# A change to a kernel

A Trainium2 kernel in Tile for eight cores. Each change is traced through the code before it is run; then its result is given, and at the end why.

## The inputs

From the reference program:

~~~python
D_MODEL = 1024
BATCH = 1
SEQ = 512
DEPTH = 2
CHUNK = 64
QBLOCK = 128
HEAD_DIM = 64
HEADS_A = 8
HEADS_B = 8
WIDTH_A = HEADS_A * HEAD_DIM
WIDTH_B = HEADS_B * HEAD_DIM
D_MIX = WIDTH_A + WIDTH_B
IDX_HEADS = 8
IDX_DIM = 64
TOPK_MAX = 256
N_BUCKETS = 32
MAX_DISTANCE = 128
ALPHA = (2.0 * DEPTH) ** 0.25
DN_BETA = (8.0 * DEPTH) ** -0.25
LN_EPS = 1e-5
SPLIT_SIZES = (WIDTH_A, WIDTH_A, WIDTH_A, WIDTH_A,
               WIDTH_B, WIDTH_B, WIDTH_B, WIDTH_B,
               IDX_HEADS * IDX_DIM, IDX_DIM, IDX_HEADS)
N_IN = int(sum(SPLIT_SIZES))
SPLIT_POINTS = tuple(int(v) for v in np.cumsum(SPLIT_SIZES)[:-1])
V_COLS = ((2 * WIDTH_A, 3 * WIDTH_A), (4 * WIDTH_A + 2 * WIDTH_B, 4 * WIDTH_A + 3 * WIDTH_B))
kernel_name = "hybrid_stickbreak_dsa_deepnorm"
_drawn_inputs = setup_float32
def setup_float32(seed: int = 0) -> dict:
    key = jax.random.key(0)
    k_x, k_in, k_out, k_g, k_b, k_rb = jax.random.split(key, 6)
    x = jax.random.normal(k_x, (BATCH, SEQ, D_MODEL), jnp.float32)
    col_scale = np.ones((N_IN,), np.float32)
    for lo, hi in V_COLS:
        col_scale[lo:hi] = DN_BETA
    w_in = (jax.random.normal(k_in, (DEPTH, D_MODEL, N_IN), jnp.float32)
            * (D_MODEL ** -0.5) * jnp.asarray(col_scale))
    w_out = jax.random.normal(k_out, (DEPTH, D_MIX, D_MODEL), jnp.float32) * (D_MIX ** -0.5) * DN_BETA
    ln_g = 1.0 + 0.02 * jax.random.normal(k_g, (DEPTH, D_MODEL), jnp.float32)
    ln_b = 0.02 * jax.random.normal(k_b, (DEPTH, D_MODEL), jnp.float32)
    rel_bias = 0.5 * jax.random.normal(k_rb, (N_BUCKETS, HEADS_B), jnp.float32)
    return {"x": x, "w_in": w_in, "w_out": w_out, "ln_g": ln_g, "ln_b": ln_b,
            "rel_bias": rel_bias}
def setup_float32(seed=0):
    import zlib
    import numpy as np
    out = dict(_drawn_inputs(seed))
    spreads = {}
    factors = {'rel_bias': 6.778}
    for name, (base, spread) in spreads.items():
        noise = np.random.default_rng([zlib.crc32(name.encode()), seed]).standard_normal(out[name].shape)
        drawn = base * np.exp(spread * noise) if base else spread * noise
        out[name] = __import__('jax').numpy.asarray(drawn.astype(out[name].dtype))
    for name, factor in factors.items():
        out[name] = (out[name] * factor).astype(out[name].dtype)
    return out
def setup_inputs():
    return {k: jnp.asarray(v).astype(jnp.bfloat16) for k, v in setup_float32(0).items()}
~~~

## The kernel

This version passes the check below. Parts that the changes do not touch are left out, as marked.

~~~python
import math
import numpy as np
import ml_dtypes
import concourse.bass as bass
from concourse import mybir
BF = mybir.dt.bfloat16
F32 = mybir.dt.float32
ALU = mybir.AluOpType
AF = mybir.ActivationFunctionType
AX = mybir.AxisListType
ALPHA = (2.0 * 2) ** 0.25
NEG = -1.0e30
NCORE = 8
TOPK = 128
# ... lines 15 to 42 stand in the diff
def _bucket_ranges():
    return [8, 12, 16, 23, 32, 46, 64, 91]
def _bucket(rel):
    n = abs(rel)
    if n < 8:
        b = n
    else:
        b = 7 + sum(n >= e for e in _bucket_ranges())
    return b + (16 if rel > 0 else 0)
def _constants():
    p = np.arange(128)
    ident = np.eye(128)
    i2 = (p[:, None] % 64 == np.arange(64)[None, :]).astype(np.float32)
    tril = -(p[:, None] >= p[None, :]).astype(np.float32)
    nones = -np.ones((128, 128))
    smask = NEG * (p[:, None] >= p[None, :])
    cst = np.concatenate([ident, i2, -i2, tril, nones, smask], axis=1).astype(ml_dtypes.bfloat16)
    onehot = np.zeros((32, 1024), np.float32)
    for i in range(1023):
        onehot[_bucket(i - 511), i] = 1.0
    tie = (0x8D00 + np.arange(512)).astype(np.uint16).view(ml_dtypes.bfloat16)
    pen = np.empty((NCORE, 512), ml_dtypes.bfloat16)
    for c in range(NCORE):
# ... lines 66 to 84 stand in the diff
    x, w_in, w_out = ins["x"], ins["w_in"], ins["w_out"]
    ln_g, ln_b, rel_bias = ins["ln_g"], ins["ln_b"], ins["rel_bias"]
    out = outs[0]
    cst_np, onehot_np, pen_np = _constants()
    cst_d = nc.inline_tensor(cst_np, name="cst_const")
# ... lines 90 to 96 stand in the diff
    groups = [list(range(NCORE))]
    with tc.sbuf_pool(name="cp", bufs=1) as cp, tc.sbuf_pool(name="wp", bufs=1) as wp, \
            tc.sbuf_pool(name="sp", bufs=1) as sp, \
            tc.psum_pool(name="pp", bufs=1) as pp:
        def bank(i, shape, dtype, name):
            return pp.tile(shape, dtype, name=name, tag=f"bank{i}")
        nc.scalar.preload_act_table_set("natural_log_exp_and_others")
        xr = cp.tile([128, 512], BF, name="xr")
        for hf in range(2):
            (nc.sync if hf == 0 else nc.scalar).dma_start(
                out=xr[64 * hf:64 * hf + 64, :], in_=x[0, bass.ds(pid * 64, 64), 512 * hf:512 * hf + 512])
        idt = cp.tile([128, 256], BF, name="idt")
        nc.gpsimd.dma_start(out=idt[:], in_=cst_d[:, 0:256])
        ident, i2 = idt[:, 0:128], idt[:, 128:192]
        wix, wh, wo = [], [], []
        for l in range(2):
            wix.append(wp.tile([128, 8, 584], BF, name=f"wix{l}"))
            wh.append(wp.tile([128, 8, 4, 2, 64], BF, name=f"wh{l}"))
# ... lines 115 to 121 left out
        def load_idx(l):
            if l == 0:
                yield nc.sync.dma_start(out=wix[l][:, :, 512:584], in_=wv[l][:, :, 4608:4680])
                for h in range(2):
                    yield nc.sync.dma_start(out=wix[l][:, 4 * h:4 * h + 4, 0:512], in_=wv[l][:, 4 * h:4 * h + 4, 4096:4608])
            else:
                for h in range(4):
                    yield nc.sync.dma_start(out=wix[l][:, 2 * h:2 * h + 2, :], in_=wv[l][:, 2 * h:2 * h + 2, 4096:4680])
        def load_heads(l, which):
            for i in which:
                for ab in range(2):
                    yield nc.sync.dma_start(out=wh[l][:, :, i, ab, :],
                                            in_=wv[l][:, :, bass.ds(pid * 64 + (ab * 2048 + i * 512), 64)])
        def load_out(l):
            for k in (4, 5, 6, 7, 0, 1, 2, 3):
                yield nc.sync.dma_start(out=wo[l][:, k, :], in_=ov[l][:, k, :])
        list(load_idx(0))
        rb = cp.tile([32, 8], BF, name="rb")
        oh = cp.tile([32, 576], BF, name="oh")
        cst = cp.tile([128, cst_np.shape[1] - 256], BF, name="cst")
# ... lines 142 to 150 stand in the diff
            for t, src in ((grow[l], ln_g), (brow[l], ln_b)):
                for hf in range(2):
                    yield nc.sync.dma_start(out=t[64 * hf:64 * hf + 64, :],
                                            in_=src[l, 512 * hf:512 * hf + 512].partition_broadcast(64))
        def load_const(which):
            if which == 0:
# ... lines 157 to 163 stand in the diff
        def load_bias():
            src = bass.AP(tensor=scr[:, :].tensor, offset=0, ap=[[1, 64], [576, 8], [1, 512]])
            nc.sync.dma_start(out=kTa[0:64], in_=src)
        def later_loads(first, depth, *groups):
            paced = []
            for g in groups:
                for ld in g:
                    after(ld, paced[-depth] if len(paced) >= depth else first)
                    paced.append(ld)
        def after_bias(copies):
            nc.scalar.dma_start(out=scr[:, :], in_=copies[1][0])
            load_bias()
        after_step = {
            (0, "dsb"): after_bias,
            (0, "qg"): lambda ins: later_loads(ins, 4, load_norm(0), load_out(0)),
            (0, "oa"): lambda ins: later_loads(ins, 4, load_idx(1), load_heads(1, (1, 0))),
            (1, "qg"): lambda ins: later_loads(ins, 3, load_out(1), load_norm(1)),
        }
        qz = cp.tile([128, 512], BF, name="qz")
        nc.gpsimd.memset(qz[64:128], 0.0)
        warm = cp.tile([128, 512], BF, name="warm")
        nc.vector.memset(warm[:], 1.0)
        ones1 = cp.tile([1, 64], BF, name="ones1")
        nc.gpsimd.memset(ones1[:], 1.0)
        epst = cp.tile([128, 1], F32, name="epst")
        nc.gpsimd.memset(epst[:], 1e-5 / ALPHA ** 2)
        qbd = []
        for l in range(2):
            t = cp.tile([128, 4, 128], BF, name=f"qbd{l}")
            nc.gpsimd.memset(t[:], 0.0)
            qbd.append(t)
        lna = cp.tile([128, 1], F32, name="lna")
        nc.gpsimd.memset(lna[:], -math.log(ALPHA))
        def spare(l):
            return [b for b in range(1, 8) if l < 0 or b not in BANKS[l]["yr"]]
        def keep_warm(n, b):
            if n:
                t = bank(b, [128, 512], F32, "idle")
# ... lines 202 to 208 stand in the diff
        gBa = [cp.tile([128, 8, 64], BF, name=f"gBa{l}") for l in range(2)]
        mAa = [cp.tile([64, 8, 64], BF, name=f"mAa{l}") for l in range(2)]
# ... lines 211 to 225 stand in the diff
                def exchange(dst, src, full, sm):
                    inc = cc.remote_dma_broadcast_einops(dst, src, remote_sem=sm, rearrange="R P S F -> S P R F")
# ... lines 228 to 236 stand in the diff
                    for k in range(2):
                        nc.tensor.transpose(tp[:, k, :], hn[:, 256 * q + 128 * k:256 * q + 128 * k + 128], ident)
# ... lines 239 to 256 stand in the diff
                else:
                    later_loads(kio_copy, 4, load_heads(1, (3, 2)))
                psw = bank(free[3], [128, 8], F32, "psw")
                rows = [hTo[:, (k % 4) // 2, 2 * (k // 4) + k % 2, :] for k in range(8)]
                for k in range(8):
                    for hh in range(2):
                        nc.tensor.matmul(psw[64 * hh:64 * hh + 64, :], lhsT=rows[k], rhs=wix[l][:, k, 576:584],
                                         start=(k == 0), stop=(k == 7))
                psq = bank(free[0], [128, 4, 64], F32, "psq")
                for h in range(2):
                    for j in range(4):
                        for k in range(4 * h, 4 * h + 4):
                            nc.tensor.matmul(psq[:, j, :], lhsT=wix[l][:, k, 128 * j:128 * j + 128], rhs=rows[k],
                                             start=(j == 0 and k == 0), stop=(j == 3 and k == 7))
                    keep_warm(FILL[l][1][h], free[4])
                for hh in range(2):
                    s = slice(64 * hh, 64 * hh + 64)
                    nc.scalar.copy(qbd[l][s, :, s], psq[s, :, :])
                w4 = sp.tile([128, 4], BF, name="w4")
                for hh in range(2):
                    s = slice(64 * hh, 64 * hh + 64)
                    nc.vector.tensor_copy(w4[s, :], psw[s, hh::2])
                dg = sp.tile([128, 4, 64], BF, name="dg")
                nc.vector.tensor_tensor(out=dg[:], in0=i2.unsqueeze(1).to_broadcast([128, 4, 64]),
                                        in1=w4[:].unsqueeze(2).to_broadcast([128, 4, 64]), op=ALU.mult)
                sa = bank(0, [128, 256], F32, "sa")
                sb = sp.tile([128, 512], F32, name="sb")
                def score(j, weights, terms):
                    for hf in range(2):
                        nc.tensor.matmul(sa[64 * hf:64 * hf + 64, :], lhsT=weights, rhs=terms[:, hf::2],
                                         start=(j < 0), stop=(j == 3))
                score(-1, ones1[:], pen)
                steps = {}
                def step(f):
                    steps[f.__name__] = f
                    return f
                def steps_of(name, keys):
                    def add(f):
                        for k in keys:
                            steps[f"{name}{k}"] = lambda k=k: f(k)
                        return f
                    return add
# ... lines 299 to 301 left out
                @steps_of("zp", range(4))
                def _(j):
                    zp[j] = opened(f"zp{j}", [128, 512])
                    nc.tensor.matmul(zp[j][:], lhsT=qbd[l][:, j, :], rhs=kia[l][:].rearrange("p r f -> p (r f)"),
                                     start=True, stop=True)
                @steps_of("rl", range(4))
# ... lines 308 to 312 left out
                steps_of("sc", range(4))(lambda j: score(j, dg[:, j, :], rl[j]))
                steps_of("fx", range(6))(lambda i: keep_warm(2, BANKS[l][f"fx{i}"]))
                steps["fw"] = lambda: keep_warm(FILL[0][4], BANKS[0]["fw"])
                @step
                def bps():
                    P["bps"] = [bank(b, [8, 288], F32, "bps") for b in BANKS[l]["bps"]]
                    for hf in range(2):
                        nc.tensor.matmul(P["bps"][hf][:], lhsT=rb[:], rhs=oh[:, 288 * hf:288 * hf + 288], start=True,
                                         stop=True)
                @step
                def dsb():
                    t = cp.tile([8, 576], BF, name="dsb")
                    last = [nc.scalar.copy(t[:, 288 * hf:288 * hf + 288], P["bps"][hf][:]) for hf in range(2)][1]
                    return last, (t[:],)
                l1 = sp.tile([128, 4, 8], F32, name="l1")
                l2 = sp.tile([128, 4, 8], F32, name="l2")
                wk = sp.tile([128, 4, 64], F32, name="wk")
                qs = sp.tile([128, 2], F32, name="qs")
                guess = sp.tile([128, 1], F32, name="guess")
                ge = sp.tile([128, 512], BF, name="ge")
                cnt = sp.tile([128, 1], F32, name="cnt")
                jc = sp.tile([128, 512], BF, name="jc")
                cand = sp.tile([128, 512], F32, name="cand")
                idx = sp.tile([128, 1], F32, name="idx")
                pick = sp.tile([128, 24], F32, name="pick")
                hit = sp.tile([128, 1], F32, name="hit")
                near = sp.tile([128, 24], F32, name="near")
                hj = sp.tile([1, 64], F32, name="hj")
                miss = sp.tile([1, 1], F32, name="miss")
                val = sp.tile([128, 1], F32, name="val")
                pj = sp.tile([128, 24], F32, name="pj")
                vsw = sp.tile([128, 1], F32, name="vsw")
                thr = sp.tile([128, 1], F32, name="thr")
                mpen = sp.tile([128, 512], BF, name="mpen")
                sbp = sp.tile([128, 512], F32, name="sbp")
                P = {}
                @step
                def S1():
                    for i in range(4):
                        nc.vector.max(out=l1[:, i, :], in_=sa[:, i::4])
                @step
                def S2():
                    for i in range(4):
                        nc.vector.match_replace(out=wk[:, i, :], in_to_replace=l1[:, i, :], in_values=sa[:, i::4],
                                                imm_value=3 * NEG)
                @step
                def sbc():
                    for sg_ in range(2):
                        for hf in range(2):
                            nc.scalar.mul(sb[64 * sg_:64 * sg_ + 64, 256 * hf:256 * hf + 256],
                                          sa[64 * hf:64 * hf + 64, :], 1.0 - 2.0 * sg_)
                @step
# ... lines 365 to 371 stand in the diff
                        nc.vector.max(out=l2[:, i, :], in_=wk[:, i, :])
                @step
                def QS():
                    nc.vector.tensor_reduce(out=qs[:], in_=l2[:, :, 3::4].rearrange("p s c -> p c s"), axis=AX.X,
                                            op=ALU.add)
                @step
                def tg():
                    P["tg"] = opened("tg", [128, 1])
                    nc.tensor.matmul(P["tg"][:], lhsT=w12, rhs=qs[:, 0:1], start=True, stop=False)
                    nc.tensor.matmul(P["tg"][:], lhsT=w16, rhs=qs[:, 1:2], start=False, stop=True)
                @steps_of("gues", "s")
                def _(k):
                    nc.vector.tensor_scalar(out=guess[:], in0=P["tg"][:], scalar1=selc[:, 1:2], scalar2=selc[:, 2:3],
                                            op0=ALU.max, op1=ALU.min)
                @steps_of("g", "e")
                def _(k):
                    nc.vector.tensor_scalar(out=ge[:], in0=sb[:], scalar1=guess[:, 0:1], scalar2=None, op0=ALU.is_ge)
                @steps_of("cn", "t")
                def _(k):
                    nc.scalar.activation(jc[:], ge[:], AF.Copy, accum_out=cnt[:])
                @steps_of("can", "d")
                def _(k):
                    nc.vector.scalar_tensor_tensor(out=cand[:], in0=ge[:], scalar=-FAR, in1=sb[:], op0=ALU.mult,
                                                   op1=ALU.add)
                @steps_of("id", "x")
                def _(k):
                    nc.vector.tensor_scalar(out=idx[:], in0=cnt[:], scalar1=-1.0, scalar2=selc[:, 0:1], op0=ALU.mult,
                                            op1=ALU.add)
                @steps_of("pic", "k")
                def _(k):
                    nc.vector.tensor_scalar(out=pick[:], in0=ranks, scalar1=idx[:, 0:1], scalar2=0.0, op0=ALU.is_equal,
                                            op1=ALU.add, accum_out=hit[:])
                @steps_of("p", (1, 2, 3, 4, 5))
                def _(k):
                    i = 8 * ((k - 1) // 2)
                    if k % 2:
                        nc.vector.max(out=near[:, i:i + 8], in_=cand[:])
                    else:
                        nc.vector.match_replace(out=cand[:], in_to_replace=near[:, i:i + 8], in_values=cand[:],
                                                imm_value=-3.0e38)
                @step
                def hp():
                    P["hp"] = opened("hp", [1, 64])
                    nc.tensor.matmul(P["hp"][:], lhsT=hit[:], rhs=iif[:, 0:64], start=True, stop=True)
                @steps_of("h", "j")
                def _(k):
                    nc.vector.tensor_scalar(out=hj[:], in0=P["hp"][:], scalar1=1.0 / 1024, scalar2=0.0,
                                            op0=ALU.not_equal, op1=ALU.add, accum_out=miss[:])
                @steps_of("va", "l")
                def _(k):
                    nc.vector.scalar_tensor_tensor(out=pj[:], in0=pick[:], scalar=1.0, in1=near[:], op0=ALU.mult,
                                                   op1=ALU.mult, accum_out=val[:])
                @steps_of("vs", "w")
                def _(k):
                    nc.vector.tensor_copy(vsw[0:64, :], val[64:128, :])
                    nc.vector.tensor_copy(vsw[64:128, :], val[0:64, :])
                @steps_of("th", "r")
                def _(k):
                    nc.vector.scalar_tensor_tensor(out=thr[:], in0=val[:], scalar=vsw[:, 0:1], in1=selc[:, 3:4],
                                                   op0=ALU.subtract, op1=ALU.mult)
                @steps_of("I", "f")
                def _(k):
                    missed = nc.vector.value_load(miss[:].bitcast(mybir.dt.int32))
                    with tc.If(missed > 0):
                        lst = sp.tile([128, 128], F32, name="lst")
                        wa = sp.tile([128, 256], F32, name="wa")
                        for i in range(16):
                            m8 = lst[:, 8 * i:8 * i + 8]
                            cur = sa if i == 0 else wa
                            nc.vector.max(out=m8, in_=cur[:])
                            if i < 15:
                                nc.vector.match_replace(out=wa[:], in_to_replace=m8, in_values=cur[:],
                                                        imm_value=3 * NEG)
                        lsw = sp.tile([128, 128], F32, name="lsw")
                        nc.vector.tensor_copy(lsw[0:64, :], lst[64:128, :])
                        nc.vector.tensor_copy(lsw[64:128, :], lst[0:64, :])
                        nc.vector.tensor_tensor(out=lst[:], in0=lst[:], in1=lsw[:, ::-1], op=ALU.max)
                        nc.vector.tensor_reduce(out=thr[:], in_=lst[:], axis=AX.X, op=ALU.min)
                        nc.vector.tensor_scalar(out=thr[:], in0=thr[:], scalar1=0.5 * NEG, scalar2=None, op0=ALU.max)
                @steps_of("mpe", "n")
                def _(k):
                    nc.vector.tensor_scalar(out=mpen[:], in0=sbp[:], scalar1=thr[:, 0:1], scalar2=NEG,
                                            op0=ALU.is_lt, op1=ALU.mult)
# ... lines 455 to 466 stand in the diff
                eg = sp.tile([128, 512], F32, name="eg")
                sg = sp.tile([128, 8, 64], BF, name="sg")
                gB = sp.tile([128, 4, 64], BF, name="gB")
# ... lines 470 to 482 stand in the diff
                        P["v"] = opened("v0", [128, 4, 128])
# ... lines 484 to 495 stand in the diff
                def eg2():
                    nc.scalar.activation(eg[:], eg[:], AF.Ln, bias=1.0)
# ... lines 498 to 506 stand in the diff
                        nc.gpsimd.tensor_copy(gB[64 * hh:64 * hh + 64, :, :], gBa[l][64:128, hh::2, :])
                spl, at, lns = {}, {}, {}
                for b in range(4):
                    lns[b] = sp.tile([128, 512], F32, name=f"ab{b}")
                    spl[b] = sp.tile([128, 512], BF, name=f"spl{b}")
                    at[b] = sp.tile([128, 512], BF, name=f"at{b}")
                def stick(key, b, stop):
                    n = 512 - 128 * b
                    P[key] = opened(key, [128, 512])
                    nc.tensor.matmul(P[key][:, 0:n], lhsT=kT[:, 128 * b:128 * b + 128], rhs=qz[:, 128 * b:],
                                     start=True, stop=False)
                    nc.tensor.matmul(P[key][:, 0:128], lhsT=ident, rhs=spen, start=False, stop=stop)
                    return n
                steps_of("za", range(4))(lambda b: stick(f"za{b}", b, True))
                steps_of("e", range(4))(lambda b: nc.scalar.activation(
                    lns[b][:, 0:512 - 128 * b], P[f"za{b}"][:, 0:512 - 128 * b], AF.Exp))
                steps_of("c", range(4))(lambda b: nc.gpsimd.tensor_scalar(
                    out=lns[b][:, 0:512 - 128 * b], in0=lns[b][:, 0:512 - 128 * b], scalar1=CAP, scalar2=None,
                    op0=ALU.min))
                steps_of("l", range(4))(lambda b: nc.scalar.activation(
                    lns[b][:, 0:512 - 128 * b], lns[b][:, 0:512 - 128 * b], AF.Ln, bias=1.0))
                steps_of("sp", range(4))(lambda b: nc.vector.tensor_tensor(
                    out=spl[b][:, 0:512 - 128 * b], in0=P[f"za{b}"][:, 0:512 - 128 * b],
                    in1=lns[b][:, 0:512 - 128 * b], op=ALU.max))
                @steps_of("zb", range(4))
                def _(b):
                    n = stick(f"zb{b}", b, False)
                    for b2 in range(b, 4):
                        nc.tensor.matmul(P[f"zb{b}"][:, 128 * (b2 - b):n], lhsT=tril if b2 == b else nones,
                                         rhs=spl[b2][:, 0:512 - 128 * b2], start=False, stop=(b2 == 3))
                steps_of("at", range(4))(lambda b: nc.scalar.activation(
                    at[b][:, 0:512 - 128 * b], P[f"zb{b}"][:, 0:512 - 128 * b], AF.Exp))
                @step
                def oa():
                    P["oa"] = opened("oa", [64, 512])
                    for b in range(4):
# ... lines 543 to 555 stand in the diff
                @steps_of("lg", range(4))
                def _(j):
                    P[f"lg{j}"] = opened(f"lg{j}", [128, 512])
                    for hh in range(2):
                        nc.tensor.matmul(P[f"lg{j}"][64 * hh:64 * hh + 64, :], lhsT=qBa[:, 2 * j + hh, :],
                                         rhs=kTa[:, 2 * j + hh, :], start=True, stop=True)
                steps_of("nx", range(4))(lambda j: nc.vector.tensor_tensor_reduce(
                    out=lm[j][:], in0=P[f"lg{j}"][:], in1=mpen[:], scale=-1.0, scalar=3.0e38, op0=ALU.add, op1=ALU.min,
                    accum_out=nmx[j][:]))
# ... lines 565 to 579 stand in the diff
                    for b in range(4):
                        for hh in range(2):
                            s = slice(64 * hh, 64 * hh + 64)
                            nc.tensor.matmul(P[f"op{j}"][s, :], lhsT=vBa[l][:, 2 * j + hh, 64 * b:64 * b + 64],
                                             rhs=pT[j][:, b, s], start=(b == 0), stop=(b == 3))
                steps_of("mB", range(4))(lambda j: nc.vector.tensor_tensor(
                    out=mB[j][:], in0=P[f"op{j}"][:], in1=gB[:, j, :], op=ALU.mult))
                y, added = [], []
                @step
                def yr():
                    for q in range(2):
                        y.append(bank(BANKS[l]["yr"][q], [128, 256], F32, f"y{q}"))
                        nc.tensor.matmul(y[q][:], lhsT=ident, rhs=hn[:, 256 * q:256 * q + 256], start=True, stop=False)
                def out_proj(k, m):
                    added.append(k)
                    for q in range(2):
                        for hf in range(2):
                            o = 512 * hf + 256 * q
                            nc.tensor.matmul(y[q][64 * hf:64 * hf + 64, :], lhsT=m, rhs=wo[l][:, k, o:o + 256],
                                             start=False, stop=(len(added) == 8))
                steps_of("yB", range(4))(lambda j: out_proj(4 + j, mB[j][:]))
                steps_of("y", "A")(lambda _: [out_proj(k, mA4[:, k, :]) for k in range(4)])
                for name in ORDER[l]:
                    done = steps[name]()
# ... lines 604 to 608 left out
                for q in range(2):
                    nc.scalar.activation(jk[:, 256 * q:256 * q + 256], y[q][:], AF.Square, accum_out=st[:, 2 + q:3 + q])
                    nc.vector.tensor_reduce(out=st[:, 1 - q:2 - q], in_=y[1 - q][:], axis=AX.X, op=ALU.add)
                pst = bank(spare(l)[0], [128, 4], F32, "pst")
                nc.tensor.matmul(pst[:], lhsT=iif, rhs=st[:], start=True, stop=True)
                keep_warm(FILL[l][3], spare(l)[4])
                mv = sp.tile([128, 2], F32, name="mv")
                nc.vector.tensor_reduce(out=mv[:], in_=pst[:].rearrange("p (a b) -> p a b", b=2), axis=AX.X, op=ALU.add)
                nv = sp.tile([128, 1], F32, name="nv")
                nc.vector.scalar_tensor_tensor(out=nv[:], in0=mv[:, 0:1], scalar=mv[:, 0:1], in1=mv[:, 1:2],
                                               op0=ALU.mult, op1=ALU.subtract)
                lv = sp.tile([128, 1], F32, name="lv")
                nc.scalar.activation(lv[:], nv[:], AF.Ln, scale=-1.0, bias=epst[:, 0:1])
                rstd = sp.tile([128, 1], F32, name="rstd")
                nc.scalar.activation(rstd[:], lv[:], AF.Exp, scale=-0.5)
                yo = sp.tile([128, 512], BF, name="yo", bufs=2)
                t = sp.tile([128, 512], F32, name="t")
                for q in range(2):
                    c = slice(256 * q, 256 * q + 256)
                    nc.vector.scalar_tensor_tensor(out=t[:, c], in0=y[q][:], scalar=mv[:, 0:1], in1=grow[l][:, c],
                                                   op0=ALU.subtract, op1=ALU.mult)
                for q in range(2):
                    c = slice(256 * q, 256 * q + 256)
# ... lines 632 to 640 stand in the diff
                    o = 512 * hf + 256 * q
                    (nc.sync if hf == 0 else nc.scalar).dma_start(
                        out=out[0, :, o:o + 256].rearrange("(s r) c -> r s c", r=64), in_=fin[q][64 * hf:64 * hf + 64])
~~~

## The check

Each version is built for the chip and then run in the instruction-level simulator with its race detector on. The run must end, and the outputs must be finite and agree with the reference within bounds. A version can fail by a data race, a semaphore race, a deadlock, NaN or inf, wrong values, a read of memory that it has not written, or a refusal by the build. The simulator fills memory that was never written with NaN and refuses most reads of bytes that still belong to an earlier tile. Tile gives a tile its slot at its first write; tiles of one tag take their slots in the order in which the code first writes them, while other ready work may be reordered; a deadlock over slots is found when the kernel is built.

## Change 1, to the kernel above

~~~diff
--- before.py
+++ after.py
@@ -15,28 +15,34 @@
 CAP = 2.0 ** 60
 FAR = 2.0 ** 101
 ORDER = [t.split() for t in (
-    "yr zp0 zp1 rl0 zp2 rl1 zp3 rl2 sc0 rl3 sc1 sc2 sc3 fw S1 S2 pk0 S3 sbc QS bps tg dsb pk1 guess sbq ge cand "
-    "pq0 cnt p1 kT pq1 idx pick p2 XkT hp qg p3 pg0 qz XqB hj p4 za3 za1 p5 e3 za2 e1 pg1 c3 val c1 vsw l3 thr e2 "
-    "za0 If eg1 sp3 v0 c2 e0 mpen lg2 l1 v1 c0 gc nx2 v2 l2 sp1 ex2 lg0 sp2 v3 cg l0 rs2 zb2 ps2 v sp0 zb3 pt2 "
-    "at2 zb1 at3 XvB pT2 eg2 nx0 zb0 at1 sg lg1 at0 lg3 nx1 ex0 XgB oa nx3 ex1 fx0 mA ex3 fx1 rs1 rs0 XmA ps0 op2 "
-    "rs3 ps1 gcp pt0 ps3 pt1 pT0 pt3 mB2 pT1 op0 pT3 yB2 mB0 op1 op3 mB1 acp yB0 mB3 yB1 yB3 yA",
-    "pq0 zp2 zp0 rl2 zp1 zp3 rl0 rl1 pq1 rl3 sc0 qg sc1 sc2 sc3 pk0 qz S1 XqB S2 pk1 S3 sbc QS tg kT v0 guess sbq "
-    "XkT ge za3 za1 cand za0 e3 za2 e1 pg0 c3 p1 e2 cnt c1 p2 pg1 l3 e0 sp3 p3 c2 l1 idx lg3 p4 c0 lg2 l2 v1 eg1 "
-    "p5 v2 gc sp2 v3 cg pick l0 sp1 hp v val zb2 sp0 zb1 at2 vsw XvB hj eg2 thr zb0 If mpen at1 zb3 sg nx3 yr at0 "
-    "lg1 nx2 at3 lg0 ex3 oa XgB nx1 ex2 fx0 mA ex1 fx1 nx0 XmA fx2 rs2 rs1 rs3 ex0 ps2 fx3 gcp ps3 ps1 pt2 rs0 "
-    "pt3 ps0 pT2 pt1 pT3 pt0 pT1 acp op2 pT0 op3 mB2 op1 op0 yB2 mB0 yA mB1 mB3 yB3 yB0 yB1",
+    "zp1 zp0 rl1 zp2 rl0 zp3 rl2 rl3 sc0 sc1 sc2 sc3 fw S1 S2 pk0 S3 sbc bps QS pk1 dsb tg sbq pq0 guess ge pq1 "
+    "cand cnt pq2 pq3 idx p1 pk2 qg p2 pk3 XqB qz pg0 kT p3 XkT za3 za2 pick e3 za0 p4 e2 c3 za1 e0 pg1 c2 p5 e1 "
+    "pg2 l3 c1 pg3 sp3 l2 val sp2 hp eg1 zb3 vsw zb2 c0 thr at3 hj gc If lg2 lg3 at2 mpen lg1 l1 v0 cg nx2 l0 v1 "
+    "sp1 ex2 v2 sp0 v3 eg2 rs2 nx1 zb0 nx3 v sg ps2 zb1 at0 pt2 at1 yr XvB XgB pT2 ex1 lg0 oa ex3 rs1 nx0 fx0 oae "
+    "ps1 fx1 rs3 ex0 ps3 XmA pt1 gcp pt3 pT1 rs0 pT3 ps0 op1 op3 op2 mB1 mB3 pt0 mB2 yB2 pT0 yB1 acp yB3 op0 yA "
+    "mB0 yB0",
+    "pk0 pq0 zp0 zp1 rl0 zp2 rl1 zp3 rl2 pq1 rl3 sc0 sc1 sc2 sc3 pq2 S1 pq3 S2 pk1 qg S3 sbq pk2 sbc QS pk3 qz tg "
+    "kT v0 guess ge za3 za2 cand e3 za1 e2 za0 XkT XqB c3 cnt pg0 p1 c2 e0 pg1 idx p2 l3 pg2 c0 e1 sp3 l2 pg3 p3 "
+    "zb3 sp2 eg1 v1 p4 c1 at3 l0 v2 pick p5 gc lg3 cg v3 sp0 l1 lg1 v sp1 hp zb2 val hj XvB vsw zb0 eg2 thr If "
+    "mpen zb1 at2 sg at0 nx1 yr at1 lg2 nx3 lg0 ex1 XgB oa ex3 rs1 nx0 fx0 ps1 oae fx1 rs3 ps3 ex0 nx2 fx2 XmA "
+    "gcp pt3 rs0 ex2 pt1 ps0 fx3 pT1 pT3 pt0 rs2 ps2 op1 pT0 pt2 mB1 op0 pT2 yB1 acp op3 mB0 op2 mB3 yB0 mB2 yB3 "
+    "yB2 yA",
 )]
 BANKS = (
-    dict(zp0=5, zp1=4, zp2=3, zp3=2, bps=(3, 4), fw=2, pk0=2, tg=5, pq0=4, pg0=3, hp=2, za3=4, zb3=2, za2=5,
-         zb2=5, za1=2, zb1=0, za0=1, zb0=2, v0=0, lg0=4, pt0=0, op0=0, lg1=4, pt1=4, op1=4, lg2=4, pt2=3,
-         op2=2, lg3=0, pt3=3, op3=3, fx0=4, fx1=0, yr=(7, 6), oa=2),
-    dict(zp0=5, zp1=4, zp2=6, zp3=3, pk0=3, tg=7, pq0=7, pg0=2, hp=2, za3=7, zb3=0, za2=6, zb2=6, za1=3,
-         zb1=3, za0=5, zb0=2, v0=4, lg0=4, pt0=1, op0=1, lg1=3, pt1=3, op1=3, lg2=1, pt2=0, op2=0, lg3=7,
-         pt3=4, op3=4, fx0=1, fx1=3, fx2=0, fx3=4, yr=(6, 5), oa=0),
+    dict(zp0=6, zp1=7, zp2=5, zp3=4, bps=(4, 6), fw=4, pk0=5, tg=7, pq0=6, pg0=7, hp=5, za3=5, zb3=2, za2=6,
+         zb2=6, za1=3, zb1=0, za0=4, zb0=4, v0=6, lg0=3, pt0=3, op0=3, lg1=0, pt1=0, op1=0, lg2=2, pt2=6,
+         op2=6, lg3=1, pt3=2, op3=2, fx0=6, fx1=2, yr=(4, 1), oa=0),
+    dict(zp0=5, zp1=4, zp2=3, zp3=2, pk0=7, tg=2, pq0=6, pg0=5, hp=4, za3=2, zb3=2, za2=7, zb2=7, za1=3,
+         zb1=0, za0=4, zb0=3, v0=6, lg0=5, pt0=2, op0=2, lg1=5, pt1=6, op1=6, lg2=6, pt2=3, op2=3, lg3=2,
+         pt3=3, op3=6, fx0=2, fx1=3, fx2=0, fx3=0, yr=(7, 4), oa=0),
 )
-PT_DVE = ((0, 1, 2), (0, 3))
-SG_DVE, QZ_DVE = (1, 0), (0, 0)
-KQ = ((0, 1, 4, 5), (2, 3, 6, 7))
+ENGINE = (
+    dict(pT0="ACT", pT1="ACT", pT2="DVE", pT3="DVE", sg="POOL", qz="DVE", ps0="ACT", ps1="DVE", ps2="DVE",
+         ps3="DVE", sbq="ACT", acp="DVE"),
+    dict(pT0="DVE", pT1="DVE", pT2="DVE", pT3="ACT", sg="POOL", qz="DVE", ps0="DVE", ps1="POOL", ps2="DVE",
+         ps3="DVE", sbq="POOL", acp="POOL"),
+)
+KQ = ((0, 1), (4, 5), (2, 3), (6, 7))
 FILL = ((9, (3, 1), 4, 7, 4), (0, (0, 0), 0, 0, 0))
 def input_shard_spec():
     return {}
@@ -66,19 +72,13 @@
         pen[c] = tie
         pen[c, 64 * (c + 1):] = NEG
     return cst, onehot.astype(ml_dtypes.bfloat16), pen
-def _constants_f32():
-    p = np.arange(128)
-    same = (p[:, None] % 64 == p[None, :] % 64).astype(np.float32)
-    sign = np.where(p < 64, 1.0, -1.0)[None, :]
-    rank = np.broadcast_to(np.arange(1, 25), (128, 24))
-    return np.concatenate([same / 1024, same * sign * (1.125 / 8), same * sign * (-0.125 / 8), rank],
-                          axis=1).astype(np.float32)
 def _select_consts():
-    o = np.empty((NCORE, 128, 4), np.float32)
+    o = np.empty((NCORE, 128, 28), np.float32)
+    o[:, :, 4:] = np.arange(1, 25)
     for c in range(NCORE):
         k = min(TOPK, 64 * (c + 1))
-        o[c, :64] = (k, 0.5 * NEG, 3.0e38, 1.0)
-        o[c, 64:] = (513 - k, -3.0e38, -0.5 * NEG, -1.0)
+        o[c, :64, :4] = (k, 0.5 * NEG, 3.0e38, 1.0)
+        o[c, 64:, :4] = (513 - k, -3.0e38, -0.5 * NEG, -1.0)
     return o
 def kernel(tc, ins, outs):
     nc = tc.nc
@@ -90,7 +90,6 @@
     onehot_d = nc.inline_tensor(onehot_np, name="onehot_const")
     pen_d = nc.inline_tensor(pen_np, name="pen_const")
     scr = nc.dram_tensor("bias_scratch", (8, 576), BF)
-    f32_d = nc.inline_tensor(_constants_f32(), name="f32_const")
     flip_d = nc.inline_tensor(np.tile(np.eye(64)[::-1], (1, 8)).astype(ml_dtypes.bfloat16), name="flip_const")
     sel_d = nc.inline_tensor(_select_consts(), name="select_const")
     pid = nc.partition_id()
@@ -142,9 +141,12 @@
         tril, nones, spen = [cst[:, 128 * i:128 * i + 128] for i in range(3)]
         pen = cp.tile([1, 512], BF, name="pen")
         nc.scalar.dma_start(out=pen[:], in_=pen_d[bass.ds(pid, 1), :])
-        f32c = cp.tile([128, 408], F32, name="f32c")
-        iif, w16, w12, ranks = f32c[:, 0:128], f32c[:, 128:256], f32c[:, 256:384], f32c[:, 384:408]
-        selc = cp.tile([128, 4], F32, name="selc")
+        f32c = cp.tile([128, 384], F32, name="f32c")
+        iif, w16, w12 = f32c[:, 0:128], f32c[:, 128:256], f32c[:, 256:384]
+        for i, by in enumerate((1 / 1024, 1 / 1024, 1.125 / 8, -1.125 / 8, -0.125 / 8, 0.125 / 8)):
+            nc.gpsimd.tensor_scalar(out=f32c[:, 64 * i:64 * i + 64], in0=i2, scalar1=by, scalar2=None, op0=ALU.mult)
+        selc = cp.tile([128, 28], F32, name="selc")
+        ranks = selc[:, 4:28]
         grow = [cp.tile([128, 512], BF, name=f"grow{l}") for l in range(2)]
         brow = [cp.tile([128, 512], BF, name=f"brow{l}") for l in range(2)]
         def load_norm(l):
@@ -157,7 +159,6 @@
                 yield nc.sync.dma_start(out=oh[:], in_=onehot_d[:, bass.ds(448 - 64 * pid, 576)])
                 yield nc.sync.dma_start(out=rb[:], in_=rel_bias[:, :])
                 yield nc.sync.dma_start(out=selc[:], in_=sel_d[bass.ds(pid, 1)].rearrange("o p c -> (o p) c"))
-                yield nc.sync.dma_start(out=f32c[:], in_=f32_d[:, :])
             else:
                 yield nc.sync.dma_start(out=cst[:], in_=cst_d[:, 256:])
                 yield nc.sync.dma_start(out=qBa[0:64].rearrange("p s f -> p (s f)"), in_=flip_d[:, :])
@@ -202,7 +203,7 @@
                 for _ in range(n):
                     nc.tensor.matmul(t[:], lhsT=warm[:, 0:128], rhs=warm[:], start=True, stop=True)
         kia = [cp.tile([128, 8, 64], BF, name=f"kia{l}") for l in range(2)]
-        hT = [[cp.tile([128, 8, 4, 64], BF, name=f"hT{l}{h}") for h in range(2)] for l in range(2)]
+        hT = [[cp.tile([128, 8, 2, 64], BF, name=f"hT{l}{i}") for i in range(4)] for l in range(2)]
         kTa = cp.tile([128, 8, 512], BF, name="kTa")
         vBa = [cp.tile([128, 8, 256], BF, name=f"vBa{l}") for l in range(2)]
         qBa = cp.tile([128, 8, 64], BF, name="qBa")
@@ -211,15 +212,16 @@
         fin = [cp.tile([128, 8, 256], BF, name=f"fin{q}") for q in range(2)]
         shared = []
         for l in range(2):
-            shared += [kia[l][:], hT[l][0][:], hT[l][1][:], vBa[l][:], gBa[l][:], mAa[l][:]]
+            shared += [kia[l][:], *(t[:] for t in hT[l]), vBa[l][:], gBa[l][:], mAa[l][:]]
         shared += [kTa[64:128], qBa[64:128], fin[0][:], fin[1][:]]
         order = {mybir.EngineType.PE, mybir.EngineType.DVE, mybir.EngineType.Activation, mybir.EngineType.Pool,
                  mybir.EngineType.SP}
-        with tc.collective(replica_groups=groups, shared_outs=shared, sems=18) as cc, \
+        ENG = {"DVE": nc.vector, "POOL": nc.gpsimd}
+        with tc.collective(replica_groups=groups, shared_outs=shared, sems=22) as cc, \
                 tc.manual_schedule(engines=order):
             hn = xr
             for l in range(2):
-                sem = cc.sems[8 * l:8 * l + 8]
+                sem = cc.sems[10 * l:10 * l + 10]
                 def gather(dst, src, sm):
                     inc = cc.remote_dma_broadcast_einops(dst, src, remote_sem=sm, repeat="R p f -> S p R f")
                     return lambda full: cc.wait_inc(sm, inc, acquire=[full])
@@ -228,9 +230,10 @@
                     cc.wait_inc(sm, inc, acquire=[full])
                 hTo = sp.tile([128, 2, 4, 64], BF, name="hTo", bufs=2)
                 free = spare(l - 1)
-                def gather_rows(q):
-                    gather(hT[l][q][:].rearrange("p r k f -> p r (k f)"), hTo[:, q].rearrange("p k f -> p (k f)"),
-                           sem[1 + 5 * q])(hT[l][q][:])
+                def gather_rows(q, h):
+                    i = 2 * q + h
+                    gather(hT[l][i][:].rearrange("p r k f -> p r (k f)"),
+                           hTo[:, q, 2 * h:2 * h + 2].rearrange("p k f -> p (k f)"), sem[1 + i])(hT[l][i][:])
                 keep_warm(FILL[l][0], free[4])
                 for q in range(2):
                     tp = bank(free[q], [128, 2, 128], BF, f"tp{q}")
@@ -239,18 +242,18 @@
                     (nc.scalar.copy if q == 0 else nc.vector.tensor_copy)(
                         hTo[:, q].rearrange("p (h k) r -> p k h r", h=2), tp[:].rearrange("p k (h r) -> p k h r", h=2))
                     if q == 0 and l == 1:
-                        gather_rows(0)
+                        gather_rows(0, 0)
                 ps = bank(free[2], [128, 64], F32, "kips")
                 for q in range(2):
                     for j in range(4):
                         for hh in range(2):
-                            nc.tensor.matmul(ps[64 * hh:64 * hh + 64, :], lhsT=wix[l][:, KQ[q][j], 512:576],
+                            nc.tensor.matmul(ps[64 * hh:64 * hh + 64, :], lhsT=wix[l][:, KQ[2 * q + j // 2][j % 2], 512:576],
                                              rhs=hTo[:, q, j, :], start=(q + j == 0), stop=(q + j == 4))
                 kio = sp.tile([128, 64], BF, name="kio")
                 kio_copy = nc.vector.tensor_copy(kio[:], ps[:])
                 gather(kia[l][:], kio[:], sem[0])(kia[l][:])
-                for q in range(l, 2):
-                    gather_rows(q)
+                for i in range(l, 4):
+                    gather_rows(i // 2, i % 2)
                 if l == 0:
                     later_loads(kio_copy, 7, load_heads(0, (1,)), load_const(0), load_heads(0, (0,)), load_const(1),
                                 load_heads(0, (3, 2)))
@@ -365,7 +368,11 @@
                 def sbq():
                     for half in range(2):
                         for hf in range(2):
-                            nc.scalar.copy(sbp[64 * half:64 * half + 64, hf::2], sa[64 * hf:64 * hf + 64, :])
+                            if ENGINE[l]["sbq"] == "ACT":
+                                nc.scalar.copy(sbp[64 * half:64 * half + 64, hf::2], sa[64 * hf:64 * hf + 64, :])
+                            else:
+                                nc.gpsimd.tensor_copy(sbp[64 * half:64 * half + 64, hf::2],
+                                                      sb[0:64, 256 * hf:256 * hf + 256])
                 @step
                 def S3():
                     for i in range(4):
@@ -455,12 +462,20 @@
                 def project(key, i, h):
                     if h == 0:
                         P[key] = opened(f"{key}0", [128, 512])
-                    for j in range(4):
+                    for j in range(2):
                         nc.tensor.matmul(P[key][:], lhsT=wh[l][:, KQ[h][j], i, :, :].rearrange("p a c -> p (a c)"),
                                          rhs=hT[l][h][:, :, j, :], start=(h + j == 0), stop=(h + j == 4))
-                steps_of("pk", (0, 1))(lambda h: project("pk", 1, h))
-                steps_of("pq", (0, 1))(lambda h: project("pq", 0, h))
-                steps_of("pg", (0, 1))(lambda h: project("pg", 3, h))
+                steps_of("pk", range(4))(lambda h: project("pk", 1, h))
+                steps_of("pq", range(4))(lambda h: project("pq", 0, h))
+                steps_of("pg", range(4))(lambda h: project("pg", 3, h))
+                def copy_on(name, out, in_):
+                    e = ENGINE[l][name]
+                    return nc.scalar.copy(out, in_) if e == "ACT" else ENG[e].tensor_copy(out, in_)
+                def scale_on(name, out, in_, by):
+                    e = ENGINE[l][name]
+                    if e == "ACT":
+                        return nc.scalar.mul(out, in_, by)
+                    return ENG[e].tensor_scalar(out=out, in0=in_, scalar1=by, scalar2=None, op0=ALU.mult)
                 kT = sp.tile([128, 512], BF, name="kT")
                 qg = sp.tile([128, 512], BF, name="qg")
                 v = sp.tile([128, 2, 4, 64], BF, name="v")
@@ -470,13 +485,11 @@
                 mA = sp.tile([64, 8, 64], BF, name="mA")
                 mA4 = sp.tile([128, 4, 64], BF, name="mA4")
                 steps["kT"] = lambda: nc.scalar.copy(kT[:], P["pk"][:])
-                steps["XkT"] = lambda: gather(kTa[64:128], kT[64:128, :], sem[2])(kTa[64:128])
+                steps["XkT"] = lambda: gather(kTa[64:128], kT[64:128, :], sem[5])(kTa[64:128])
                 steps["qg"] = lambda: nc.scalar.mul(qg[64:128], P["pq"][64:128], 0.125)
                 steps["XqB"] = lambda: exchange(qBa[64:128], qg[64:128].rearrange("p (s f) -> p s f", f=64), qBa[64:128],
-                                                sem[3])
-                steps["qz"] = lambda: (nc.vector.tensor_scalar(
-                    out=qz[0:64], in0=P["pq"][0:64], scalar1=0.125, scalar2=None, op0=ALU.mult) if QZ_DVE[l]
-                    else nc.scalar.mul(qz[0:64], P["pq"][0:64], 0.125))
+                                                sem[6])
+                steps["qz"] = lambda: scale_on("qz", qz[0:64], P["pq"][0:64], 0.125)
                 @steps_of("v", range(4))
                 def _(b2):
                     if b2 == 0:
@@ -484,12 +497,12 @@
                     for k in range(8):
                         for b1 in range(2):
                             nc.tensor.matmul(P["v"][64 * b1:64 * b1 + 64, b2, :],
-                                             lhsT=hT[l][k // 4][:, 2 * b2 + b1, k % 4, :],
-                                             rhs=wh[l][:, KQ[k // 4][k % 4], 2, :, :].rearrange("p a c -> p (a c)"),
+                                             lhsT=hT[l][k // 2][:, 2 * b2 + b1, k % 2, :],
+                                             rhs=wh[l][:, KQ[k // 2][k % 2], 2, :, :].rearrange("p a c -> p (a c)"),
                                              start=(k == 0), stop=(k == 7))
                 steps["v"] = lambda: nc.scalar.copy(v[:].rearrange("p a b d -> p b a d"),
                                                     P["v"][:].rearrange("p b (a d) -> p b a d", a=2))
-                steps["XvB"] = lambda: gather(vBa[l][:], v[:, 1].rearrange("p b d -> p (b d)"), sem[4])(vBa[l][:])
+                steps["XvB"] = lambda: gather(vBa[l][:], v[:, 1].rearrange("p b d -> p (b d)"), sem[7])(vBa[l][:])
                 steps["eg1"] = lambda: nc.scalar.activation(eg[:], P["pg"][:], AF.Exp, scale=-1.0)
                 steps["cg"] = lambda: nc.gpsimd.tensor_scalar(out=eg[:], in0=eg[:], scalar1=CAP, scalar2=None, op0=ALU.min)
                 @step
@@ -498,9 +511,9 @@
                     nc.scalar.activation(eg[:], eg[:], AF.Exp, scale=-1.0, bias=lna[:, 0:1])
                 gc = sp.tile([128, 512], BF, name="gc")
                 steps["gc"] = lambda: nc.scalar.copy(gc[:], P["pg"][:])
-                steps["sg"] = lambda: (nc.vector if SG_DVE[l] else nc.gpsimd).tensor_tensor(
+                steps["sg"] = lambda: ENG[ENGINE[l]["sg"]].tensor_tensor(
                     out=sg[:].rearrange("p s f -> p (s f)"), in0=gc[:], in1=eg[:], op=ALU.mult)
-                steps["XgB"] = lambda: exchange(gBa[l][64:128], sg[64:128], gBa[l][:], sem[7])
+                steps["XgB"] = lambda: exchange(gBa[l][:], sg[:], gBa[l][:], sem[9])
                 @step
                 def gcp():
                     for hh in range(2):
@@ -543,13 +556,13 @@
                         last = nc.tensor.matmul(P["oa"][:, 128 * b:512], lhsT=v[:, 0, b, :], rhs=at[b][:, 0:512 - 128 * b],
                                          start=(b == 0), stop=(b == 3))
                     return last
-                steps["mA"] = lambda: nc.vector.tensor_tensor(
-                    out=mA[:], in0=P["oa"][:].rearrange("p (s f) -> p s f", f=64), in1=sg[0:64], op=ALU.mult)
-                steps["XmA"] = lambda: exchange(mAa[l][:], mA[:], mAa[l][:], sem[5])
+                steps["oae"] = lambda: nc.scalar.copy(mA[:], P["oa"][:].rearrange("p (s f) -> p s f", f=64))
+                steps["XmA"] = lambda: exchange(mAa[l][:], mA[:], mAa[l][:], sem[8])
                 @step
                 def acp():
                     for hh in range(2):
-                        nc.gpsimd.tensor_copy(mA4[64 * hh:64 * hh + 64, :, :], mAa[l][:, hh::2, :])
+                        ENG[ENGINE[l]["acp"]].tensor_tensor(out=mA4[64 * hh:64 * hh + 64, :, :], in0=mAa[l][:, hh::2, :],
+                                                            in1=gBa[l][0:64, hh::2, :], op=ALU.mult)
                 nmx, lm, pr, pT, sm, rs, mB = [[sp.tile(shape, dt_, name=f"{n}{j}") for j in range(4)] for n, shape, dt_ in (
                     ("nmx", [128, 1], F32), ("lm", [128, 512], F32), ("pr", [128, 512], BF), ("pT", [128, 4, 128], BF),
                     ("sm", [128, 1], F32), ("rs", [128, 1], F32), ("mB", [128, 64], BF))]
@@ -565,15 +578,13 @@
                 steps_of("ex", range(4))(lambda j: nc.scalar.activation(
                     pr[j][:], lm[j][:], AF.Exp, scale=-1.0, bias=nmx[j][:, 0:1], accum_out=sm[j][:]))
                 steps_of("rs", range(4))(lambda j: nc.vector.reciprocal(rs[j][:], sm[j][:]))
-                steps_of("ps", range(4))(lambda j: nc.vector.tensor_scalar(
-                    out=pr[j][:], in0=pr[j][:], scalar1=rs[j][:, 0:1], scalar2=None, op0=ALU.mult))
+                steps_of("ps", range(4))(lambda j: scale_on(f"ps{j}", pr[j][:], pr[j][:], rs[j][:, 0:1]))
                 @steps_of("pt", range(4))
                 def _(j):
                     P[f"pt{j}"] = opened(f"pt{j}", [128, 4, 128], BF)
                     for b in range(4):
                         nc.tensor.transpose(P[f"pt{j}"][:, b, :], pr[j][:, 128 * b:128 * b + 128], ident)
-                steps_of("pT", range(4))(lambda j: (nc.vector.tensor_copy if j in PT_DVE[l] else nc.scalar.copy)(
-                    pT[j][:], P[f"pt{j}"][:]))
+                steps_of("pT", range(4))(lambda j: copy_on(f"pT{j}", pT[j][:], P[f"pt{j}"][:]))
                 @steps_of("op", range(4))
                 def _(j):
                     P[f"op{j}"] = opened(f"op{j}", [128, 64])
@@ -632,9 +643,9 @@
                     nc.vector.scalar_tensor_tensor(out=yo[:, c], in0=t[:, c], scalar=rstd[:, 0:1], in1=brow[l][:, c],
                                                    op0=ALU.mult, op1=ALU.add)
                     if l == 1:
-                        inc = cc.remote_dma_broadcast_einops(fin[q][:], yo[:, c], remote_sem=cc.sems[16 + q],
+                        inc = cc.remote_dma_broadcast_einops(fin[q][:], yo[:, c], remote_sem=cc.sems[20 + q],
                                                              repeat="R p f -> S p R f")
-                        cc.wait_inc(cc.sems[16 + q], inc, acquire=[fin[q][:]])
+                        cc.wait_inc(cc.sems[20 + q], inc, acquire=[fin[q][:]])
                 hn = yo
             for q in range(2):
                 for hf in range(2):
~~~

### Trace

1. Hunks in order.
- ORDER, BANKS, ENGINE, KQ: new step sequences, new PSUM bank map, engine table in place of PT_DVE/SG_DVE/QZ_DVE, KQ in four pairs.
- Constants: `_constants_f32` goes, selc grows from 4 to 28 columns with the ranks, and f32c is built on Pool from `i2`.
- hT: four tiles per layer of [128,8,2,64]; sems 18 to 22, ten per layer, fin on 20 and 21.
- gather_rows(q,h), kips indexing, and `range(l, 4)`.
- sbq: ACT branch reads `sa`, POOL branch reads `sb`.
- project: four calls of two chunks; v reads hT[k//2]; semaphores 5 to 9 are renumbered.
- XgB sends all 128 partitions; mA becomes `oae` (ungated copy); acp multiplies by gBa.
- ps, pT, qz, sg go through engine helpers.

2. Constants. f32c columns 0:64 and 64:128 take i2/1024. Then come +1.125/8 and -1.125/8, then -0.125/8 and +0.125/8. The removed table had sign +1 for columns below 64, so w16 = (+1.125/8, -1.125/8) and w12 = (-0.125/8, +0.125/8). These agree. i2 is idt[:,128:192], written by the Pool DMA before `i2` is used. The source and destination are both SBUF, which Pool may access. Ranks: `o[:, :, 4:]` is 1..24 and `ranks = selc[:, 4:28]` arrives with the selc DMA, 28 columns on both sides. f32c loses 96 bytes per partition and selc gains 96.

3. Do the hT chunks still match the weights? tp[:,k,64h+r] holds column chunk 4h+2q+k, and hTo slot is 2h+k. For q=0 the slots are 0,1,4,5; for q=1 they are 2,3,6,7. gather_rows i=2q+h sends slots 2h,2h+1: i=0 (0,1), i=1 (4,5), i=2 (2,3), i=3 (6,7). That is KQ exactly. kips at q=1, j=2 takes KQ[3][0]=6, slot 2, chunk 6. Source is 128 elements wide, destination [128,8,128]. Layer 1 sends i=0 early and then 1,2,3; layer 0 sends 0..3. Each tile is filled once.

4. Accumulation flags. project: h=0,j=0 gives start; h=1,j=1 gives sum 2; h=3,j=1 gives 4 and stop. No other pair reaches 4. kips: q=1,j=3 is the only sum 4. v: k=0 start, k=7 stop, with hT[3], index 1, KQ[3][1]=7. Flags and indices hold.

5. Semaphores. sem[0] kia, 1..4 rows, 5 kTa, 6 qBa, 7 vBa, 8 mAa, 9 gBa. Layer 0 uses 0..9, layer 1 uses 10..19, fin 20 and 21, 22 in all. No index is used by two exchanges.

6. Moved gate. mAa[p,r,f] is sender r's ungated output for this core's rows, and gBa[0:64][p,r,f] is the same sender's gate, since both use the same rearrange. acp takes [64,4,64] from each, both starting at partition 0, so the two SBUF inputs share a quadrant. Layer 0 order has XgB, then oae, XmA, gcp, acp; layer 1 also has XgB and XmA before acp, and yA after it. The product is computed once per element.

7. Layer 0 banks. Bank 0: sa is last read in `If`; lg1 follows; nx1 precedes zb1; at1 precedes oa; oae precedes pt1. Bank 6: dsb precedes pq0, qz precedes za2, sp2 precedes zb2, at2 precedes v0, `v` precedes pt2. Bank 4: dsb precedes za0, sp0 precedes zb0, at0 precedes yr. Bank 5: kT precedes za3, sp3 precedes hp. Each old reader is written in the code ahead of the next tile's first write.

8. Engine choices. Pool entries are sg (gc, eg in SBUF), ps1 (pr, rs in SBUF), acp (SBUF) and sbq. Pool cannot access PSUM; the sbq POOL branch avoids `sa` by reading `sb[0:64, 256 * hf:256 * hf + 256]`. ps0 on ACT passes a [128,1] scale, and the Trainium skill allows a per-partition pointer scale on that engine.

9. Does `sb` hold the right bytes in sbq? sbc writes `sb[64 * sg_:64 * sg_ + 64, 256 * hf:256 * hf + 256]` from `sa[64 * hf:...]` times 1.0 for sg_=0. So sb[0:64,0:256] is sa[0:64] and sb[0:64,256:512] is sa[64:128]. By content this equals the ACT branch, provided sbc comes first.

10. Order for that pair. Layer 0: "S3 sbc bps QS pk1 dsb tg sbq", with sbq on ACT reading `sa`, so its order against sbc is irrelevant. Layer 1: "S1 pq3 S2 pk1 qg S3 sbq pk2 sbc QS pk3". Here ENGINE[1]["sbq"] is "POOL", and sbq stands two steps ahead of sbc. The loop `for name in ORDER[l]: done = steps[name]()` calls them in that sequence.

11. Is there another writer of layer 1's `sb`? `sb = sp.tile([128, 512], F32, name="sb")` is executed afresh inside the l loop, in a pool with bufs=1. The printed writes to `sb` are the `nc.scalar.mul` calls of sbc only; ge and cand read it. When sbq's first trip (half=0, hf=0) reads sb[0:64,0:256], this tile has had no write. A dependency on a producer can be drawn only to an earlier write, and there is none. The later sbc would be ordered behind the read, not ahead of it.

12. What are the bytes then? Layer 1's tile gets its slot at its first write, in sbc. At the read, the one slot of tag `sb` still belongs to layer 0's tile, with layer 0's scores. Had the read been allowed, sbp, mpen and the selected keys would use old scores and the values would be wrong; but a Pool copy's read of bytes still owned by an earlier tile is refused first. Lines 604 to 608 are left out, but they follow a step's call and print no write here.

13. Remaining layer 1 items. pk, pq, pg each finish (pk3, pq3, pg3) before kT, qz/qg and eg1/gc. sg follows eg2 and gc. No second fault stands out there.

14. Weighing. The chunk split, flags, semaphores and moved gate hold. The read of `sb` in layer 1's sbq ahead of sbc is fixed by the written order and is met on every schedule. Wrong values would be only its consequence, and a build refusal of the unwritten tile is a lesser alternative. The forecast is a failure by reading a tile not yet written, whose slot still holds the previous layer's data.

Verdict before the run: it reads memory that it has not written, or goes out of bounds (chance of passing: 3 in 100).

### Result

The version read memory that it had not written, or went out of bounds.

~~~text
concourse.bass_interp.WorkerFailure: Worker process crashed during simulation: 1 (exit code 1), 2 (exit code 1), 3 (exit code 1), 4 (exit code 1), 5 (exit code 1), 6 (exit code 1), 7 (exit code 1), 8 (exit code 1)
Worker 1 raised RuntimeError: Attempt to read data for sbuf tensor sb_970 (id: 146) accessed memory that's potentially conflicting with
- sb_309 (line 286, id: 55)
(The other workers' errors are in this exception's `raised`, and on stderr.)
~~~

## Trying a fix

Step 11 found this fault, and steps 10 and 12 give its setting: `sb_970` is layer 1's `sb`, read by the POOL branch of `sbq` before `sbc`; `sb_309` is likely layer 0's tile, still owning the slot. A repair can put `sbc` first; reordering keeps the Pool choice.

~~~diff
--- before.py
+++ after.py
@@ -22,5 +22,5 @@
     "ps1 fx1 rs3 ex0 ps3 XmA pt1 gcp pt3 pT1 rs0 pT3 ps0 op1 op3 op2 mB1 mB3 pt0 mB2 yB2 pT0 yB1 acp yB3 op0 yA "
     "mB0 yB0",
-    "pk0 pq0 zp0 zp1 rl0 zp2 rl1 zp3 rl2 pq1 rl3 sc0 sc1 sc2 sc3 pq2 S1 pq3 S2 pk1 qg S3 sbq pk2 sbc QS pk3 qz tg "
+    "pk0 pq0 zp0 zp1 rl0 zp2 rl1 zp3 rl2 pq1 rl3 sc0 sc1 sc2 sc3 pq2 S1 pq3 S2 pk1 qg S3 sbc pk2 sbq QS pk3 qz tg "
     "kT v0 guess ge za3 za2 cand e3 za1 e2 za0 XkT XqB c3 cnt pg0 p1 c2 e0 pg1 idx p2 l3 pg2 c0 e1 sp3 l2 pg3 p3 "
     "zb3 sp2 eg1 v1 p4 c1 at3 l0 v2 pick p5 gc lg3 cg v3 sp0 l1 lg1 v sp1 hp zb2 val hj XvB vsw zb0 eg2 thr If "
~~~

`sbc` now gives layer 1's `sb` its first write, so the Pool copies depend on it and read current scores. `sbp` is complete before `mpen`. The swap adds no tile, bank or semaphore, and `sa` stays live until `If`. The other layer 1 steps and bank reuses follow their producers and readers. The remaining risk is a second fault in the resized exchanges, or a rounding effect of the ungated `mA`, that the crash hid. Chance of passing: 87 in 100.

The patched version passed the check.

The pass confirms that the reversed pair in layer 1 was the only fault the check met; the patched version was not run on a chip. The patch cures it: the Pool copies now follow the writes that they need. Only the early place of `sbq`, ahead of `sbc` and `pk2`, is given up. Putting `sbc` first is not the only possible repair: by the code, `sbq="ACT"` in layer 1's `ENGINE` entry would read `sa` and need no `sbc`, but it would take back the Pool choice. That version was not run. Layer 0 needs no mending, since `sbc` already stands ahead there and `sbq` reads `sa`.

## Why change 1 failed

Two rules decide: Tile gives a tile its slot at its first write, and the simulator refuses most reads of bytes that still belong to an earlier tile. The order of the data that they protect, `sbc` before `sbq` where `sbq` reads `sb`, comes from the code.

Before the change `sbq` copied from `sa` on ScalarE, whatever the place of `sbc`, and layer 1's order had `sbc` first as well.

A chip would be harmed (not run): `sbp` would take layer 0's scores, and `mpen` would compare them with layer 1's `thr`, so wrong keys could be masked.

The trace in hindsight. Steps 10 and 11 decided it, and step 12 rightly named the old owner of the slot. The result settles step 14's doubt whether the build would refuse first: the simulator did. The patched version's pass bears out steps 2 to 6 for the constants, chunks, flags, semaphores and moved gate as a whole, though no run tested them one by one. Step 7 traces banks 0, 4, 5 and 6 of layer 0 alone; layer 0's other banks and layer 1's new bank map rest on the pass. Step 12's remark about wrong values and step 11's about `sbc` ordered behind the read were not tested by a run.

To carry over. When a change gives a step a different source tile, or reorders the steps, look up in each layer's list whether the writer of each source comes before the step. Otherwise the slot of a per-layer tile in a one-buffer pool can still belong to the previous layer's tile and hold its data.
